# A change to a kernel

A Trainium2 kernel in Tile for eight cores. Each change is traced through the code before it is run; then its result is given, and at the end why.

## The inputs

From the reference program:

~~~python
D_MODEL = 1024
BATCH = 1
SEQ = 1024
DEPTH = 1
DEC_BATCH = 1
DEC_SEQ = 512
PAST_LEN = 128
GRID_W = 64
MIX_W = D_MODEL
HY_W = MIX_W // 2
ATT_W = MIX_W - HY_W
HEAD_DIM = 64
N_HEADS = ATT_W // HEAD_DIM
WIN_ROWS = 8
WIN_COLS = 16
SHORT_CONV = 3
POS_EMB_DIM = 33
POS_BANDS = (POS_EMB_DIM - 1) // 2
FILTER_HIDDEN = 64
FAST_DECAY_PCT = 0.3
SLOW_DECAY_PCT = 1.5
DECAY_TARGET = 1e-2
EPS = 1e-6
N_IN = 4 * HY_W + 4 * ATT_W
kernel_name = "hymba_hyena_natten_encoder"
_drawn_inputs = setup_float32
def setup_float32(seed: int = 0) -> dict:
    key = jax.random.key(0)
    ks = jax.random.split(key, 24)
    f32 = jnp.float32
    nrm = lambda k, shape, s: jax.random.normal(k, shape, f32) * s
    gain = lambda k, shape: 1.0 + 0.01 * jax.random.normal(k, shape, f32)
    return {
        "x_prompt": jax.random.normal(ks[0], (BATCH, SEQ, D_MODEL), f32),
        "x_sample": jax.random.normal(ks[1], (DEC_BATCH, DEC_SEQ, D_MODEL), f32),
        "norm_g": gain(ks[2], (DEPTH, D_MODEL)),
        "w_in": nrm(ks[3], (DEPTH, D_MODEL, N_IN), D_MODEL ** -0.5),
        "conv_w": nrm(ks[4], (DEPTH, SHORT_CONV, 3 * HY_W), SHORT_CONV ** -0.5),
        "conv_b": nrm(ks[5], (DEPTH, 3 * HY_W), 0.01),
        "f_w1": nrm(ks[6], (DEPTH, POS_EMB_DIM, FILTER_HIDDEN), POS_EMB_DIM ** -0.5),
        "f_b1": nrm(ks[7], (DEPTH, FILTER_HIDDEN), 0.1),
        "f_fr1": gain(ks[8], (DEPTH, FILTER_HIDDEN)),
        "f_w2": nrm(ks[9], (DEPTH, FILTER_HIDDEN, FILTER_HIDDEN), FILTER_HIDDEN ** -0.5),
        "f_b2": nrm(ks[10], (DEPTH, FILTER_HIDDEN), 0.1),
        "f_fr2": gain(ks[11], (DEPTH, FILTER_HIDDEN)),
        "f_w3": nrm(ks[12], (DEPTH, FILTER_HIDDEN, 2 * HY_W), FILTER_HIDDEN ** -0.5),
        "hy_bias": nrm(ks[13], (DEPTH, HY_W), 0.5),
        "qn_g": gain(ks[14], (DEPTH, HEAD_DIM)),
        "kn_g": gain(ks[15], (DEPTH, HEAD_DIM)),
        "rpb": nrm(ks[16], (DEPTH, N_HEADS, 2 * WIN_ROWS - 1, 2 * WIN_COLS - 1), 0.02),
        "on_hy": gain(ks[17], (DEPTH, HY_W)),
        "on_att": gain(ks[18], (DEPTH, ATT_W)),
        "w_out": nrm(ks[19], (DEPTH, MIX_W, D_MODEL), MIX_W ** -0.5),
    }
def setup_float32(seed=0):
    import zlib
    import numpy as np
    out = dict(_drawn_inputs(seed))
    spreads = {}
    factors = {'norm_g': 5.363,
     'conv_b': 23.715,
     'f_fr1': 8.0,
     'f_fr2': 8.0,
     'qn_g': 8.0,
     'kn_g': 8.0,
     'rpb': 31.664,
     'on_hy': 64.0,
     'on_att': 64.0}
    for name, (base, spread) in spreads.items():
        noise = np.random.default_rng([zlib.crc32(name.encode()), seed]).standard_normal(out[name].shape)
        drawn = base * np.exp(spread * noise) if base else spread * noise
        out[name] = __import__('jax').numpy.asarray(drawn.astype(out[name].dtype))
    for name, factor in factors.items():
        out[name] = (out[name] * factor).astype(out[name].dtype)
    return out
def setup_inputs():
    return {k: jnp.asarray(v).astype(jnp.bfloat16) for k, v in setup_float32(0).items()}
~~~

## The kernel

This version passes the check below. Parts that the changes do not touch are left out, as marked.

~~~python
import contextlib
import math
import ml_dtypes
import numpy as np
import concourse.bass as bass
from concourse import mybir
from concourse.libnrt import PhysicalAddress, get_dma_mask_from_physical, logical_to_physical_core_id
A = mybir.AluOpType
AF = mybir.ActivationFunctionType
BF, F16, F32, U16 = mybir.dt.bfloat16, mybir.dt.float16, mybir.dt.float32, mybir.dt.uint16
ET = mybir.EngineType
KB = [0, 8, 24, 32]
NEG = -1e30
EPS = 1e-6
MAGIC = 12582912.0
PI2 = 2.0 * math.pi
LNEXP = "natural_log_exp_and_others"
EXPT = "exp_and_others"
DBG = None
def input_shard_spec():
    return {}
def _dft(L):
    i = 2 * np.arange(L, dtype=np.int64) + 1
    ph = (np.outer(i, i) % (8 * L)) * (math.pi / (4 * L))
    return np.ascontiguousarray(np.cos(ph).reshape(L // 128, 128, L).transpose(1, 0, 2)).astype(np.float16)
def _zpos(L):
    t01 = np.linspace(0.0, 1.0, L)
    w = 2.0 * math.pi * np.arange(L) / L
    f = np.linspace(1e-4, 15, 16)
    z = np.concatenate([t01[:, None], np.cos(w[:, None] * f), -np.sin(w[:, None] * f)], 1)
    return np.concatenate([z, z[-1:]], 0)
CO = {}
def _consts():
    c = {}
    parts = []
    def add(nm, arr):
        a = np.ascontiguousarray(arr)
        full = np.zeros((128,) + a.shape[1:], a.dtype)
        full[:a.shape[0]] = a
        b = full.reshape(128, -1).view(np.uint16)
        o = sum(p.shape[1] for p in parts)
        CO[nm] = (o, b.shape[1])
        parts.append(b)
    h = np.float16
    add("id", np.eye(128, dtype=h))
    add("jj", np.eye(128, dtype=h)[::-1])
    add("id2", np.tile(np.eye(64, dtype=h), (2, 1)))
    add("bo", np.kron(np.eye(2), np.ones((64, 64))).astype(h))
    b2 = np.zeros((2, 32, 63, 2), h)
    for y in range(63):
        if 0 <= 46 - y < 31:
            for q in range(2):
                b2[q, 46 - y, y, q] = 1
    add("b2", b2.reshape(64, 126))
    w = np.zeros((4, 32, 63, 4), h)
    for x in range(63):
        if 0 <= x - 16 < 31:
            for k in range(4):
                w[k, x - 16, x, k] = 1
    add("ww", w.reshape(128, 252))
    ms = np.zeros((4, 16, 2, 32))
    mt = np.zeros((32, 4, 4, 16))
    for b in range(4):
        for qc in range(16):
            cs = min(max(16 * b + qc - 8, 0), 48)
            for kc in range(32):
                if not (cs <= KB[b] + kc < cs + 16):
                    ms[b, qc, :, kc] = NEG
                    mt[kc, :, b, qc] = NEG
    rs = np.zeros((4, 16, 2, 16))
    for q in range(2):
        for d in range(16):
            if not 3 <= d - q <= 10:
                rs[:, :, q, d] = NEG
    rt = np.zeros((32, 4, 12))
    for k in range(4):
        for d in range(12):
            if not 3 <= 11 - d + k <= 10:
                rt[:, k, d] = NEG
    bf = ml_dtypes.bfloat16
    add("ms", ms.reshape(128, 32).astype(bf))
    add("mt", mt.reshape(128, 64).astype(bf))
    add("rs", rs.reshape(128, 16).astype(bf))
    add("rt", rt.reshape(128, 12).astype(bf))
    cs = np.zeros((128, 12, 2), np.float32)
    dec = np.zeros((8, 128, 12, 128), np.float64)
    zc = np.zeros((33, 2, 770))
    deltas = np.abs(np.linspace(math.log(1e-2) / 1.5, math.log(1e-2) / 0.3, 1024))
    for L, g0, col in ((1024, 0, 0), (512, 8, 513)):
        n = L // 128
        th = math.pi * (2 * np.arange(L) + 1) / (4 * L)
        sg = (-1.0) ** np.arange(L)
        cs[:, g0:g0 + n, 0] = (np.cos(th) / L).reshape(n, 128).T
        cs[:, g0:g0 + n, 1] = (sg * np.sin(th) / L).reshape(n, 128).T
        t = np.linspace(0.0, 1.0, L)
        df = np.exp(-t[:, None] * deltas[None, 0:512])
        db = np.zeros((L, 512))
        db[:-1] = np.exp(-t[1:, None] * deltas[None, 512:])
        d = np.stack([df, db], 1).reshape(n, 128, 2, 8, 64).transpose(3, 1, 0, 2, 4)
        dec[:, :, g0:g0 + n] = d.reshape(8, 128, n, 128)
        z = _zpos(L)
        hl = L // 2
        for hh in range(2):
            zc[:, hh, col:col + hl + 1] = z[hh * hl:hh * hl + hl + 1].T
    add("cs", cs.reshape(128, 24))
    hi = zc.astype(np.float16)
    lo = (zc - hi.astype(np.float64)).astype(np.float16)
    c["zc"] = np.concatenate([hi, lo], 0)
    c["cst"] = np.ascontiguousarray(np.concatenate(parts, 1))
    c["dec"] = dec.astype(np.float16)
    c["m1"] = _dft(1024)
    c["m5"] = _dft(512)
    return c
def kernel(tc, ins, outs):
    nc = tc.nc
    C = {k: nc.inline_tensor(v, name="k_" + k) for k, v in _consts().items()}
    I = {k: v[0] for k, v in ins.items()}
    pid = nc.sync.partition_id()
    pidg = nc.gpsimd.partition_id()
    pida = nc.scalar.partition_id()
    dyn = lambda n: bass.ds(pid * n, n)
    V, P, S, T = nc.vector, nc.gpsimd, nc.scalar, nc.tensor
    dma = nc.sync.dma_start
    def dump(name, ap):
        if DBG is not None and name in DBG:
            dma(out=DBG[name][:], in_=ap)
    with tc.sbuf_pool(name="sb", bufs=1) as pool, tc.psum_pool(name="ps", bufs=8) as pp, \
            tc.manual_schedule(engines={ET.PE, ET.Activation}):
        cnt = [0]
        def ps():
            cnt[0] += 1
            return pp.tile([128, 512], F32, name=f"ps{cnt[0]}", tag="ps")
        def sb(name, shape, dt, tag=None):
            return pool.tile(shape, dt, name=name, tag=tag or name)
        gd = P.dma_start
        gdyn = lambda n: bass.ds(pidg * n, n)
        one = lambda ap: ap.unsqueeze(0)
        par = sb("par", [24, 64], BF)
# ... lines 139 to 150 left out
        wsrc = I["w_in"].rearrange("(k p) (s m) -> p k s m", p=128, s=8)
        def wload(*ss, eng=dma, i=pid):
            for s_ in ss:
                eng(out=wg[:, :, s_], in_=wsrc[:, :, s_, bass.ds(i * 64, 64)])
# ... lines 155 to 170 left out
        wload(6, 7)
        for i, nme in enumerate(["qn_g", "kn_g", "f_b1", "f_fr1", "f_b2", "f_fr2"]):
            gd(out=par[14 + i:15 + i, 0:64], in_=one(I[nme][:]))
        gd(out=rp4[:, 0, 0:31], in_=I["rpb"][bass.ds(pidg, 1), :, :].rearrange("a r o -> (a r) o"))
# ... lines 175 to 184 left out
        dma(out=hyb[:], in_=I["hy_bias"][dyn(64)].partition_broadcast(128))
        dec = sb("dec", [128, 12, 128], F16, "dec")
        dma(out=dec[:], in_=C["dec"][bass.ds(pid, 1)].rearrange("a p g c -> (a p) g c"))
        m5 = sb("m5", [128, 4, 512], F16)
        wo = sb("wo", [128, 8, 1024], BF)
        def cc_(nm, dt=F16):
            o, n = CO[nm]
            return cst[:, o:o + n].bitcast(dt)
        ident, jj, bo = cc_("id"), cc_("jj"), cc_("bo")
        id2 = cc_("id2")
        b2, ww = cc_("b2"), cc_("ww")
        cms, cmt, crs, crt = (cc_(n, BF) for n in ("ms", "mt", "rs", "rt"))
        cs = cc_("cs", F32).rearrange("p (g f) -> p g f", f=2)
        idb = sb("idb", [128, 128], BF)
        P.tensor_copy(out=idb[:], in_=ident)
        onesb = sb("onesb", [128, 128], BF)
        V.memset(onesb[:], 1.0)
        onesf = sb("onesf", [128, 128], F32)
        V.memset(onesf[:], 1.0)
        on2 = sb("on2", [128, 2], BF)
        V.memset(on2[:], 0.0)
        V.memset(on2[0:64, 0:1], 1.0)
        V.memset(on2[64:128, 1:2], 1.0)
        epst = sb("epst", [128, 1], F32)
        V.memset(epst[:], EPS)
# ... lines 210 to 212 left out
        V.tensor_copy(out=prm[:, 32:40], in_=png[:])
        def sin_layer(pa, pb, fr, frb, out):
            a = sb("fa_" + str(cnt[0]), [128, 770], F32, "fa")
            V.tensor_scalar(out=a[:, 0:512], in0=pa[:, 0:512], scalar1=fr, scalar2=frb, op0=A.mult, op1=A.add)
            V.tensor_scalar(out=a[:, 512:770], in0=pb[:, 0:258], scalar1=fr, scalar2=frb, op0=A.mult, op1=A.add)
            r = sb("fb_" + str(cnt[0]), [128, 770], F32, "fb")
            V.tensor_scalar(out=r[:], in0=a[:], scalar1=MAGIC, scalar2=-MAGIC, op0=A.add, op1=A.add)
            V.tensor_tensor(out=a[:], in0=a[:], in1=r[:], op=A.subtract)
            S.activation(out[:], a[:], AF.Sin, scale=6.283185)
        w16 = sb("w16", [128, 8, 512], F16, "w16")
        def wscale(eng, s0, n, ks=slice(0, 8)):
            if eng is S:
                for k in range(8):
                    S.activation(w16[:, k, 64 * s0:64 * (s0 + n)], wg[:, k, s0:s0 + n].rearrange("p s m -> p (s m)"), AF.Copy,
                                 scale=prm[:, 32 + k:33 + k])
            else:
                eng.tensor_tensor(out=w16[:, ks, 64 * s0:64 * (s0 + n)], in0=wg[:, ks, s0:s0 + n].rearrange("p k s m -> p k (s m)"),
                                  in1=prm[:, 32:40][:, ks].unsqueeze(2).to_broadcast([128, ks.stop - ks.start, 64 * n]), op=A.mult)
# ... lines 231 to 233 left out
        def by_tok(ap, ch):
            return ap.rearrange("p (r t) -> p r t", t=64 if ch == 2 else 128)
# ... lines 236 to 244 left out
        def token_rstd(dg):
# ... lines 246 to 250 left out
            with tc.collective(replica_groups=[list(range(8))], shared_outs=[rst[:]], sems=1) as cc:
                inc = cc.remote_dma_broadcast_einops(rst[:], mine[:], remote_sem=cc.sems[0], repeat="R p f -> S p R f")
                cc.wait_inc(cc.sems[0], inc, acquire=[rst[:]])
            del mine
            spq = tc.manual_schedule(engines={ET.SP})
            spq.__enter__()
            m1 = sb("m1", [128, 8, 1024], F16)
# ... lines 258 to 264 left out
        def rows(i):
            lo, hi = ((0, 128), (128, 192))[i]
            rv = (rsth[:, 0:512], rsth[:, 512:768])[i].rearrange("p (r t) -> p r t", r=4)
            for h in range(2):
                S.copy(out=rv[64 * h:64 * h + 64], in_=rst[64 * h:64 * h + 64, 4 * h:4 * h + 4, lo:hi])
        zv = sb("zv", [128, 1536], F16)
        qa, ka = sb("qa", [65, 4, 12, 16, 2], F16), sb("ka", [65, 4, 6, 32, 4], F16)
        vb = sb("vb", [64, 4, 6, 32, 4], F16)
        def zfull(s0, ch, ks=range(8), p=None):
            p = p or ps()
            for k in ks:
                T.matmul(p[:], lhsT=w16[:, k, 64 * s0:64 * s0 + 128], rhs=xT[:, k, 512 * ch:512 * ch + 512], start=(k == 0), stop=(k == 7))
            return p
        def z_evac(ch, p):
            z = sb(f"zqk{ch}", [128, 512], F16, f"zqk{ch % 2}")
            V.tensor_tensor(out=by_tok(z[:], ch), in0=by_tok(p[:], ch), in1=rch[ch], op=A.mult)
            return z
        def qk_sq(ch, z):
            sq = sb(f"sqk{ch}", [128, 512], F16, f"sqk{ch % 2}")
            S.activation(sq[:], z[:], AF.Square)
            return sq
        def v_blocks(ch):
            blocks(vb, zv[0:64, 512 * ch:512 * ch + 512], ch, S)
        def blocks(dst, src, ch, eng):
            for b in range(4):
                (S.copy if eng is S else eng.tensor_copy)(out=dst[0:64, b, 2 * ch:2 * ch + 2].rearrange("p t c r -> p t r c"),
                                in_=src.rearrange("p (t r c) -> p t r c", t=2, r=4)[:, :, :, KB[b]:KB[b] + 32])
        def qk_norm_mm(sq):
            p = ps()
            T.matmul(p[:], lhsT=bo, rhs=sq[:], start=True, stop=True)
            return p
        def qk_act(ch, p):
            l = sb(f"lqk{ch}", [128, 512], F32, "ln")
            S.activation(l[:], p[:], AF.Ln, scale=1.0 / 64, bias=epst[:])
            r = sb(f"rqk{ch}", [128, 512], F16, f"rqk{ch % 2}")
            S.activation(r[:], l[:], AF.Exp, scale=-0.5)
            return r
        def qk_mul(z, r):
            V.scalar_tensor_tensor(out=z[:], in0=z[:], scalar=gqk, in1=r[:], op0=A.mult, op1=A.mult)
        def q_blocks(ch, z):
            for b in range(4):
                S.copy(out=qa[0:64, b, 4 * ch:4 * ch + 4].rearrange("p m c r -> p m r c"),
                       in_=z[0:64, :].rearrange("p (m r c) -> p m r c", m=4, r=2)[:, :, :, 16 * b:16 * b + 16])
        def k_blocks(ch, z):
            blocks(ka, z[64:128, :], ch, V)
        def v_evac(ch, p):
            c = slice(512 * ch, 512 * ch + 512)
            V.tensor_tensor(out=by_tok(zv[:, c], ch), in0=by_tok(p[:], ch), in1=rch[ch], op=A.mult)
        zg = sb("zg", [128, 768], F16)
        def zhalf(s, base, n):
            p = ps()
            for k in range(8):
                for h in range(2):
                    T.matmul(p[64 * h:64 * h + 64, 0:n], lhsT=w16[:, k, 64 * s:64 * s + 64],
                             rhs=xT[:, k, base + h * n:base + h * n + n], start=(k == 0), stop=(k == 7))
            return p
        class Hy:
            def __init__(self, nm, base, n, r0):
                self.nm, self.base, self.n, self.r0 = nm, base, n, r0
                self.zp = sb("zp" + nm, [128, 3, n + 2], F16, "zp" + nm)
                P.memset(self.zp[0:64, :, 0:1], 0.0)
                P.memset(self.zp[64:128, :, n + 1:n + 2], 0.0)
                self.cv = sb("cv" + nm, [128, 3, n], F16)
            def gen(self, g):
                self.gen_a(g)
                if g < 3:
                    self.gen_b(g)
            def gen_a(self, g):
                self.post(g, zhalf(g, self.base, self.n))
            def post(self, g, p):
                n, zp, cv = self.n, self.zp, self.cv
                rs = rsth[:, self.r0:self.r0 + n]
                if g == 3:
                    V.tensor_tensor(out=zg[:, self.r0:self.r0 + n], in0=p[:, 0:n], in1=rs, op=A.mult)
                    return
                V.tensor_tensor(out=zp[:, g, 1:n + 1], in0=p[:, 0:n], in1=rs, op=A.mult)
                V.tensor_copy(out=zp[0:64, g, n + 1:n + 2], in_=zp[64:128, g, 1:2])
                V.tensor_copy(out=zp[64:128, g, 0:1], in_=zp[0:64, g, n:n + 1])
                (V if self.nm == "s" else P).tensor_scalar(out=cv[:, g], in0=zp[:, g, 1:n + 1], scalar1=cw(1, g), scalar2=cb(g),
                                                           op0=A.mult, op1=A.add)
                t0 = sb(f"t0{self.nm}{g}", [128, n], F16, "ct0")
                t2 = sb(f"t2{self.nm}{g}", [128, n], F16, f"ct2{g}")
                V.tensor_scalar(out=t2[:], in0=zp[:, g, 2:n + 2], scalar1=cw(2, g), scalar2=None, op0=A.mult)
                S.activation(t0[:], zp[:, g, 0:n], AF.Copy, scale=cw(0, g))
                (V if self.nm == "s" else P).tensor_tensor(out=cv[:, g], in0=cv[:, g], in1=t0[:], op=A.add)
                self.t2 = getattr(self, "t2", {})
                self.t2[g] = t2
            def gen_b(self, g):
                cv, t2 = self.cv, self.t2[g]
                V.tensor_tensor(out=cv[:, g], in0=cv[:, g], in1=t2[:], op=A.add)
            def u(self):
                self.ux = sb("u" + self.nm, [128, self.n], BF)
                V.tensor_tensor(out=self.ux[:], in0=self.cv[:, 1], in1=self.cv[:, 2], op=A.mult)
            def utr(self):
                n, nm, u = self.n, self.nm, self.ux
                nt = n // 128
                p = ps()
                pv = p[:].bitcast(BF)[:, 0:n].rearrange("p (j h c) -> p j h c", j=nt, h=2)
                for j in range(nt):
                    T.transpose(pv[:, j].rearrange("p h c -> p (h c)"), u[:, 128 * j:128 * j + 128], idb[:])
                uT = sb("uT" + nm, [128, 2 * nt, 64], BF)
                S.copy(out=uT[:].rearrange("p (h j) c -> p h j c", h=2), in_=pv.rearrange("p j h c -> p h j c"))
                self.uT = uT
            def urev(self):
                n, nm = self.n, self.nm
                nt = n // 64
                p = ps()
                T.matmul(p[:, 0:n], lhsT=jj, rhs=self.uT[:].rearrange("p j c -> p (j c)"), start=True, stop=True)
                ur = sb("ur" + nm, [128, nt, 64], BF)
                V.tensor_copy(out=ur[:], in_=p[:, 0:n].rearrange("p (j c) -> p j c", c=64)[:, ::-1, :])
                self.uR = ur
        class Kspec:
            def __init__(self, nm, g0, nt, M, L):
                self.nm, self.nt = nm, nt
                self.kk = kk = sb("kk" + nm, [128, 2, nt, 64], F16)
                for i, src in enumerate((hp[:, g0:g0 + nt], hmr[nm][:])):
                    p = ps()
                    for fb in range(nt):
                        for tt in range(nt):
                            T.matmul(p[:, 64 * fb:64 * fb + 64], lhsT=M[:, tt, 128 * fb:128 * fb + 128], rhs=src[:, tt, :],
                                     start=(tt == 0), stop=(tt == nt - 1))
                    S.copy(out=kk[:, i], in_=p[:, 0:64 * nt].rearrange("p (f c) -> p f c", f=nt))
                self.cc = cs[:, g0:g0 + nt, 0:1].to_broadcast([128, nt, 64])
                self.ss = cs[:, g0:g0 + nt, 1:2].to_broadcast([128, nt, 64])
                self.t = sb("kt" + nm, [128, 2, nt, 64], BF, "kt")
                self.kr, self.ks = sb("kr" + nm, [128, nt, 64], BF), sb("ks" + nm, [128, nt, 64], BF)
                self.hb = sb("hb" + nm, [128, 64], F32)
                S.activation(self.hb[:], hyb[:], AF.Copy, scale=1.0 / L)
            def real(self, E):
                kk, t, kr = self.kk, self.t, self.kr
                E.tensor_tensor(out=kr[:], in0=kk[:, 0], in1=self.cc, op=A.mult)
                E.tensor_tensor(out=t[:, 0], in0=kk[:, 1], in1=self.ss, op=A.mult)
                E.tensor_tensor(out=kr[:], in0=kr[:], in1=self.hb[:].unsqueeze(1).to_broadcast([128, self.nt, 64]), op=A.add)
                E.tensor_tensor(out=kr[:], in0=kr[:], in1=t[:, 0], op=A.add)
            def imag(self, E):
                kk, t, ks = self.kk, self.t, self.ks
                E.tensor_tensor(out=ks[:], in0=kk[:, 1], in1=self.cc, op=A.mult)
                E.tensor_tensor(out=t[:, 1], in0=kk[:, 0], in1=self.ss, op=A.mult)
                E.tensor_tensor(out=ks[:], in0=ks[:], in1=t[:, 1], op=A.subtract)
        def fwd(nm, nt, M, hy, kr, mid=None):
            U = sb("U" + nm, [128, 2, nt, 64], BF, "U")
            for i, src in enumerate((hy.uT, hy.uR)):
                if i == 1 and mid:
                    mid()
                p = ps()
                for fb in range(nt):
                    for tt in range(nt):
                        T.matmul(p[:, 64 * fb:64 * fb + 64], lhsT=M[:, tt, 128 * fb:128 * fb + 128], rhs=src[:, tt, :],
                                 start=(tt == 0), stop=(tt == nt - 1))
                S.copy(out=U[:, i], in_=p[:, 0:64 * nt].rearrange("p (f c) -> p f c", f=nt))
            m = sb("mm" + nm, [128, 4, nt, 64], BF, "mm")
            V.tensor_tensor(out=m[:, 0], in0=U[:, 0], in1=kr.kr[:], op=A.mult)
            V.tensor_tensor(out=m[:, 2], in0=U[:, 0], in1=kr.ks[:], op=A.mult)
            V.tensor_tensor(out=m[:, 1], in0=U[:, 1], in1=kr.ks[:], op=A.mult)
            Y = sb("Y" + nm, [128, 2, nt, 64], BF, "Y")
            V.tensor_tensor(out=Y[:, 0], in0=m[:, 0], in1=m[:, 1], op=A.subtract)
            V.tensor_tensor(out=m[:, 3], in0=U[:, 1], in1=kr.kr[:], op=A.mult)
            V.tensor_tensor(out=Y[:, 1], in0=m[:, 2], in1=m[:, 3], op=A.add)
            return Y
        def inv(nt, M, Y, mid=None):
            n = nt * 64
            L = 2 * n
            p = ps()
            for i in range(2):
                if i == 1 and mid:
                    mid()
                for fb in range(nt):
                    for h in range(2):
                        rhs = M[:, fb, n * h:n * h + n] if i == 0 else (M[:, fb, L - 1 - n * h:L - 1 - n * h - n:-1] if h == 0 else M[:, fb, n - 1::-1])
                        T.matmul(p[64 * h:64 * h + 64, 0:n], lhsT=Y[:, i, fb, :], rhs=rhs,
                                 start=(i == 0 and fb == 0), stop=(i == 1 and fb == nt - 1))
            return p
        fl = lambda ap: ap.rearrange("p a b c -> p (a b c)")
        ya = sb("ya", [128, 1536], BF)
        yav = ya[:].rearrange("p (m r b c) -> p b m c r", r=2, b=4, c=16)
        class Att:
            def __init__(self, nm, row0, rows, tiles):
# ... lines 442 to 447 left out
                P.memset(self.va[:, :, 0:64], 1.0)
            def smax(self, ms):
                for m in ms:
                    inter = self.rows == 16 and 2 <= m <= 5
                    t0, t1 = (0, 2) if m < 2 or self.rows == 8 else ((0, 3) if m < 4 else ((1, 4) if m < 6 else (2, 4)))
                    n = 4 * (t1 - t0)
                    p = ps()
                    for b in range(4):
                        for kr in range(4):
                            pass
                        o = p[32 * b:32 * b + 32, 0:32 * n].rearrange("p (c t r) -> p t c r", c=32, r=4)
                        T.matmul(o, lhsT=qa[0:64, b, self.m0 + m].rearrange("p c r -> p (c r)"),
                                 rhs=ka[0:64, b, self.T0 + t0:self.T0 + t1], start=True, stop=True, tile_position=(0, 32 * b))
                    d0 = 4 * t0 - 2 * m + 7
                    V.tensor_tensor_reduce(out=self.jk[:, 0:32 * n].rearrange("p (c s) -> p c s", c=32), in0=p[:, 0:32 * n].rearrange("p (c s) -> p c s", c=32),
                                           in1=(bSi if inter else bS)[:, :, d0:d0 + n], scale=1.0, scalar=-3e38, op0=A.add, op1=A.max, accum_out=self.mx[:, m:m + 1])
            def vtr(self):
                p = ps()
                pv = p[:].bitcast(F16)[:, 0:4 * self.nT * 64].rearrange("p (t c) -> p t c", c=64)
                for t in range(self.nT):
                    for b in range(4):
                        T.transpose(pv[:, 4 * t + b, :], vb[:, b, self.T0 + t].rearrange("p c r -> p (c r)"), ident[0:64, 0:64])
                S.copy(out=self.va[:, :, 64:128], in_=pv)
            def negmax(self):
                self.mn = sb("mn" + self.nm, [128, self.np], F16)
                V.tensor_scalar(out=self.mn[:], in0=self.mx[:], scalar1=-1.0, scalar2=None, op0=A.mult)
            def rowmax(self):
                mn = self.mn
                idq = ident.rearrange("p (b x) -> p b x", b=4)
# ... lines 477 to 483 left out
            def probs(self):
# ... lines 485 to 498 left out
                for grp in groups:
                    p = ps()
                    o = 0
                    for b, gi in grp:
                        for Ti, off, ra, rb, segs in base[gi]:
# ... lines 504 to 506 left out
                            for sa, se, intr in segs:
                                D = (sa - 4 * Ti + 4) // 2
# ... lines 509 to 516 left out
                    else:
                        S.activation(self.pt[:, b:b + 2, :], p[:, 0:o].rearrange("p (b c) -> p b c", b=2), AF.Exp)
            def pv(self):
                bpb = 2 if self.rows > 8 else 4
                w = 16 * self.rows
                self.pvp = []
                for b0 in range(0, 4, bpb):
                    p = ps()
                    for b in range(b0, b0 + bpb):
                        o = w * (b - b0)
                        seq = [(1, 0, 12), (0, 0, 8), (3, 8, 16), (2, 4, 16)] if self.rows > 8 else [(0, 0, 8), (1, 0, 8)]
                        for i, (Ti, ra, rb) in enumerate(seq):
                            off, _ = self.ofs[Ti]
                            T.matmul(p[:, o + 16 * ra:o + 16 * rb], lhsT=self.va[:, 4 * Ti + b, :], rhs=self.pt[:, b, off:off + 16 * (rb - ra)],
                                     start=(b == b0 and i == 0), stop=(b == b0 + bpb - 1 and i == len(seq) - 1), skip_group_check=True)
                    self.pvp.append(p)
            def fin(self):
                bpb = 2 if self.rows > 8 else 4
                w = 16 * self.rows
                lden = sb("ld" + self.nm, [128, 4 * w], F32, {"p": "fa", "s": "fb"}[self.nm])
                for i, b0 in enumerate(range(0, 4, bpb)):
                    p = self.pvp[i]
                    ld = lden[64:128, w * b0:w * b0 + 512]
                    S.activation(ld, p[0:64, :], AF.Ln)
                    S.activation(ld, ld, AF.Exp, scale=-1.0)
                    for b in range(b0, b0 + bpb):
                        o = w * (b - b0)
                        V.tensor_tensor(out=yav[64:128, b, self.m0:self.m0 + self.np],
                                        in0=p[64:128, o:o + w].rearrange("p (m c r) -> p m c r", c=16, r=2),
                                        in1=lden[64:128, w * b:w * b + w].rearrange("p (m c r) -> p m c r", c=16, r=2), op=A.mult)
        sgv, sgh = sb("sgv", [128, 1536], BF), sb("sgh", [128, 768], BF)
        def gate(dst, src, sc):
            S.activation(dst, src, AF.Tanh, scale=0.5)
            P.tensor_scalar(out=dst, in0=dst, scalar1=sc, scalar2=sc, op0=A.mult, op1=A.add)
            P.tensor_tensor(out=dst, in0=dst, in1=src, op=A.mult)
        grp8 = [list(range(8))]
        class Tail:
            def __init__(self, nm, n, c0, tok0, tk):
                self.nm, self.n, self.c0, self.tok0, self.tk = nm, n, c0, tok0, tk
                self.snd = sb("snd" + nm, [128, 8, tk + 2], BF, {"p": "dec", "s": None}[nm])
                self.rcv = sb("rcv" + nm, [128, 8, tk + 2], BF, {"p": "hd", "s": None}[nm])
                V.memset(self.snd[:, :, tk:tk + 2], 0.0)
            def hy(self, pY, cv, mid=None):
                n, nm, tk, c0, snd = self.n, self.nm, self.tk, self.c0, self.snd
                yh = sb("yh" + nm, [128, n], BF)
                V.tensor_tensor(out=yh[:], in0=pY[:, 0:n], in1=cv[:, 0], op=A.mult)
                if mid:
                    mid()
                for h in range(2):
                    V.tensor_tensor(out=snd[0:64, 4 * h:4 * h + 4, 0:tk], in0=yh[64 * h:64 * h + 64, :].rearrange("p (s t) -> p s t", t=tk),
                                    in1=sgh[64 * h:64 * h + 64, c0:c0 + n].rearrange("p (s t) -> p s t", t=tk), op=A.mult)
                self.sqh = sb("sqh" + nm, [128, n], BF)
                S.activation(self.sqh[:], yh[:], AF.Square)
            def att_sq(self):
                tok0, L = self.tok0, 2 * self.n
                self.sqa = sb("sqa" + self.nm, [128, L], BF)
                S.activation(self.sqa[64:128, :], ya[64:128, tok0:tok0 + L], AF.Square)
            def att_snd(self):
                tk, tok0, L, snd = self.tk, self.tok0, 2 * self.n, self.snd
                V.tensor_tensor(out=snd[64:128, :, 0:tk], in0=ya[64:128, tok0:tok0 + L].rearrange("p (s t) -> p s t", t=tk),
                                in1=sgv[64:128, tok0:tok0 + L].rearrange("p (s t) -> p s t", t=tk), op=A.mult)
            def ssq(self):
                tk, snd = self.tk, self.snd
                p = ps()
                nb = self.n // tk
                pq = p[:, 0:16].rearrange("p (h j f) -> p h j f", h=2, f=2)
                for j in range(nb):
                    T.matmul(pq[0:tk, :, j, 0], lhsT=self.sqh[:, tk * j:tk * j + tk], rhs=on2[:], start=True, stop=True)
                for s in range(8):
                    T.matmul(p[0:tk, 2 * s + 1:2 * s + 2], lhsT=self.sqa[64:128, tk * s:tk * s + tk], rhs=onesb[64:128, 0:1], start=True, stop=True)
                pqs = p[0:tk, 0:16].rearrange("p (s f) -> p s f", f=2)
                V.tensor_copy(out=snd[0:tk, :, tk:tk + 2], in_=pqs)
            def a2a(self, cc, rv):
                inc = cc.remote_dma_broadcast_einops(self.rcv[:], self.snd[:], remote_sem=rv, rearrange="R p S f -> S p R f")
                cc.wait_inc(rv, inc, acquire=[self.rcv[:]])
            def rs(self):
                tk = self.tk
                self.ss = ss = sb("ss" + self.nm, [128, 2], F32)
                V.tensor_reduce(out=ss[0:tk], in_=self.rcv[0:tk, :, tk:tk + 2].rearrange("p r f -> p f r"), axis=mybir.AxisListType.X, op=A.add)
                if tk == 64:
                    V.tensor_copy(out=ss[64:128], in_=ss[0:64])
            def rsqrt(self):
                ss = self.ss
                S.activation(ss[:], ss[:], AF.Ln, scale=1.0 / 512, bias=epst[:])
                S.activation(ss[:], ss[:], AF.Exp, scale=-0.5)
# ... lines 602 to 611 left out
            def proj_v(self, q, i, res):
                c = slice(256 * q, 256 * q + 256)
                t = self.tmp[:, c]
                V.scalar_tensor_tensor(out=res if i else t, in0=self.pp[q][i][:, 0:256], scalar=self.ss[:, i:i + 1],
                                       in1=t if i else xn[:, c], op0=A.mult, op1=A.add)
                if i:
                    del self.pp[q]
            def proj_s(self, q, res):
# ... lines 620 to 630 left out
                V.scalar_tensor_tensor(out=res, in0=pa_[:, 0:w], scalar=ss[:, 1:2], in1=tmp[:], op0=A.mult, op1=A.add)
        def gather(cc, rv, al, local, sent=()):
            for arm in tc.SwitchCoreId([ET.Pool], n=512):
                rank = arm.logical % 8
# ... lines 635 to 637 left out
                if rank == 0:
                    cc.wait_inc(rv, sum(bin(m).count("1") for m in masks[1:]), acquire=[al[:, 1:8]])
                else:
                    to = PhysicalAddress.from_phys(phys[0], node_id=arm.node_id_4)
                    cc.remote_dma(al[:, rank], al[:, 0], remote_sem=rv, pid=to.pnc, routing_id=to.rid, dma_engine_mask=masks[rank],
                                  local_sem=local)
                    if sent:
                        cc.wait_inc(local, len(sent) * bin(masks[rank]).count("1"), acquire_for_writing=[a[:, 0] for a in sent],
                                    block_collective=True)
        def store(pairs):
            for i in tc.Switch({ET.SP: pid}, 8):
                if i == 0:
                    for o, a in pairs:
                        dma(out=o, in_=a)
        def warm(n):
            p = ps()
            for i in range(n):
                T.matmul(p[:], lhsT=ident, rhs=wo[:, 0, 0:512], start=True, stop=True)
# ... lines 656 to 667 left out
        V.tensor_copy(out=rp4[:, 1:4], in_=rp4[:, 0:1].to_broadcast([15, 3, 32]))
# ... lines 669 to 677 left out
        V.tensor_copy(out=prm[:, 0:24], in_=pt2[:, 0:24])
# ... lines 679 to 684 left out
        m1 = token_rstd(dg)
# ... lines 686 to 689 left out
        V.tensor_scalar(out=px[:, 1:2], in0=prm[:, 17:18], scalar1=1.0 / PI2, scalar2=None, op0=A.mult)
        V.tensor_scalar(out=px[:, 3:4], in0=prm[:, 19:20], scalar1=1.0 / PI2, scalar2=None, op0=A.mult)
        V.tensor_tensor(out=px[:, 2:3], in0=px[:, 1:2], in1=prm[:, 16:17], op=A.mult)
        V.tensor_tensor(out=px[:, 4:5], in0=px[:, 3:4], in1=prm[:, 18:19], op=A.mult)
        V.tensor_scalar(out=px[0:64, 0:1], in0=prm[0:64, 14:15], scalar1=0.125, scalar2=None, op0=A.mult)
        V.tensor_copy(out=px[64:128, 0:1], in_=prm[64:128, 15:16])
        V.tensor_scalar(out=px[:, 5:7], in0=prm[:, 12:14], scalar1=0.5, scalar2=None, op0=A.mult)
# ... lines 697 to 713 left out
        S.copy(out=sS[:], in_=pS[:])
        S.copy(out=sT[:], in_=pT_[:, 0:384])
        P.tensor_tensor(out=bS[:], in0=sS[:].rearrange("p (k d) -> p k d", k=32), in1=cms.unsqueeze(2).to_broadcast([128, 32, 16]), op=A.add)
        P.tensor_tensor(out=bSi[:], in0=bS[:], in1=crs.unsqueeze(1).to_broadcast([128, 32, 16]), op=A.add)
        tv = sT[:].rearrange("p (e d q) -> p d e q", e=32, q=2)
        for b in range(4):
            e0 = 16 * b - KB[b]
            P.tensor_tensor(out=bT[:, b], in0=tv[:, :, e0:e0 + 16, :],
                            in1=cmt[:, 16 * b:16 * b + 16].unsqueeze(1).unsqueeze(3).to_broadcast([128, 6, 16, 2]), op=A.add)
            P.tensor_tensor(out=bTi[:, b], in0=bT[:, b], in1=crt.rearrange("p (d q) -> p d q", q=2).unsqueeze(2).to_broadcast([128, 6, 16, 2]), op=A.add)
        pa, pb = ps(), ps()
        for pz, c0, n in ((pa, 0, 512), (pb, 512, 258)):
            T.matmul(pz[:, 0:n], lhsT=w2b[:], rhs=h1[:, c0:c0 + n], start=True, stop=True)
        h2 = sb("h2", [128, 770], F16, "h2")
        sin_layer(pa, pb, px[:, 3:4], px[:, 4:5], h2)
        wscale(P, 3, 1)
        S.preload_act_table_set(LNEXP)
        pz60 = zfull(6, 0)
        pz61 = zfull(6, 1)
        HP = Hy("p", 0, 512, 0)
        AP_ = Att("p", 0, 16, [[(0, 8, [(0, 4, False), (4, 8, True)]), (0, 12, [(0, 4, False), (4, 12, True)])],
                               [(4, 16, [(4, 12, True), (12, 16, False)]), (8, 16, [(8, 12, True), (12, 16, False)])]])
        AS = Att("s", 16, 8, [[(0, 8, [(0, 8, False)]), (0, 8, [(0, 8, False)])]])
        z0 = z_evac(0, pz40)
        rows(0)
        q0 = qk_sq(0, z0)
        z1 = z_evac(1, pz41)
        q1 = qk_sq(1, z1)
        v_evac(0, pz60)
        v_evac(1, pz61)
        HP.gen_a(1)
        hd = sb("hd", [128, 12, 128], F16, "hd")
        for g0, ng in ((0, 4), (4, 4), (8, 2), (10, 2)):
            p = ps()
            for i in range(ng):
                g = g0 + i
                h = g // 4 if g < 8 else (g - 8) // 2
                c0 = (g % 4) * 128 if g < 8 else 513 + (g % 2) * 128
                hs = slice(64 * h, 64 * h + 64)
                for uu in range(2):
                    T.matmul(p[:, 128 * i + 64 * uu:128 * i + 64 * uu + 64], lhsT=h2[hs, c0 + uu:c0 + uu + 128],
                             rhs=w3[hs, uu, :], start=True, stop=True)
            V.tensor_tensor(out=hd[:, g0:g0 + ng], in0=p[:, 0:128 * ng].rearrange("p (g c) -> p g c", g=ng), in1=dec[:, g0:g0 + ng], op=A.mult)
        n0 = qk_norm_mm(q0)
        n1 = qk_norm_mm(q1)
        k0 = qk_act(0, n0)
        k1 = qk_act(1, n1)
        wscale(S, 0, 1)
        hp, hm = sb("hp", [128, 12, 64], F16, "h1h"), sb("hm", [128, 12, 64], F16, "h1l")
        V.tensor_tensor(out=hm[:], in0=hd[:, :, 0:64], in1=hd[:, :, 64:128], op=A.subtract)
        V.tensor_tensor(out=hp[:], in0=hd[:, :, 0:64], in1=hd[:, :, 64:128], op=A.add)
        ph2 = zhalf(2, 0, 512)
        hmr = {}
        for nm, g0, nt in (("p", 0, 8), ("s", 8, 4)):
            p = ps()
            T.matmul(p[:, 0:64 * nt], lhsT=jj, rhs=hm[:, g0:g0 + nt].rearrange("p g c -> p (g c)"), start=True, stop=True)
            hmr[nm] = sb("hmr" + nm, [128, nt, 64], F16)
            S.copy(out=hmr[nm][:], in_=p[:, 0:64 * nt].rearrange("p (g c) -> p g c", c=64)[:, ::-1, :])
        qk_mul(z0, k0)
        HP.post(2, ph2)
        q_blocks(0, z0)
        k_blocks(0, z0)
        HP.gen_b(1)
        HP.gen_a(0)
        qk_mul(z1, k1)
        q_blocks(1, z1)
        v_blocks(0)
        HP.gen_b(2)
        HP.u()
        k_blocks(1, z1)
        v_blocks(1)
        HS = Hy("s", 1024, 256, 512)
        TP = Tail("p", 512, 0, 0, 128)
        TS = Tail("s", 256, 512, 1024, 64)
        KP = Kspec("p", 0, 8, m1, 1024)
        KP.real(P)
        KP.imag(P)
        HP.utr()
        AP_.smax(range(0, 4))
        AP_.vtr()
        AP_.smax(range(4, 8))
        HP.gen_b(0)
        AP_.negmax()
        HP.urev()
        rows(1)
        KS = Kspec("s", 8, 4, m5, 512)
        KS.real(P)
        KS.imag(P)
        p = zfull(4, 2)
        z2 = z_evac(2, p)
        AP_.rowmax()
        q2 = qk_sq(2, z2)
        p = zfull(6, 2)
        v_evac(2, p)
        n2 = qk_norm_mm(q2)
        r2 = qk_act(2, n2)
        AP_.probs()
        qk_mul(z2, r2)
        HS.gen(1)
        k_blocks(2, z2)
        q_blocks(2, z2)
        v_blocks(2)
        S.preload_act_table_set(EXPT)
        HP.gen(3)
        HS.gen(3)
        HS.gen(2)
        def gate_v(ch):
            gate(sgv[64:128, 512 * ch:512 * ch + 512], zv[64:128, 512 * ch:512 * ch + 512], px[64:128, 6:7])
        def gate_h(c0, n):
            gate(sgh[:, c0:c0 + n], zg[:, c0:c0 + n], px[:, 5:6])
        def gates():
            gate_v(0)
            gate_v(1)
            gate_h(0, 512)
            AS.smax(range(4))
            AS.negmax()
        YP = fwd("p", 8, m1, HP, KP, gates)
        gate_v(2)
        gate_h(512, 256)
        S.preload_act_table_set(LNEXP)
        AS.vtr()
        AP_.pv()
        HS.u()
        AP_.fin()
        pYP = inv(8, m1, YP, AS.rowmax)
        ph0 = zhalf(0, 1024, 256)
        TP.att_sq()
        TP.att_snd()
        HS.utr()
        TP.hy(pYP, HP.cv)
        AS.probs()
        alp = [sb(f"alp{h}", [128, 2, 8, 256], BF, ("m1", "wg")[h]) for h in range(2)]
        alq = [alp[q // 2][:, q % 2] for q in range(4)]
        als = [sb(f"als{h}", [128, 8, 256], BF, ("fa", "vap")[h]) for h in range(2)]
        cst_ = contextlib.ExitStack()
        cc = cst_.enter_context(tc.collective(replica_groups=grp8, sems=9, shared_outs=[
            TP.rcv[:], TS.rcv[:], alp[0][:], alp[1][:], als[0][:], als[1][:]]))
        sem = cc.sems
        TP.ssq()
        TP.a2a(cc, sem[0])
        HS.urev()
        HS.post(0, ph0)
        TP.rs()
        YS = fwd("s", 4, m5, HS, KS)
        TP.rsqrt()
        AS.pv()
        local = sem[8]
        so = outs[1][0].rearrange("(r p) d -> p r d", p=64)
        po = outs[0][0].rearrange("(r p) d -> p r d", p=128)
        stores = [(po[:, :, 256 * q:256 * q + 256], alq[q]) for q in range(4)]
        def proj_fin(q):
            TP.proj_v(q, 0, 0)
            TP.proj_v(q, 1, alq[q][:, 0])
            gather(cc, sem[2 + q], alq[q], local)
        TP.proj_mm(0)
        proj_fin(0)
# ... lines 870 to 893 left out
~~~

## The check

Each version is built for the chip and then run in the instruction-level simulator with its race detector on. The run must end, and the outputs must be finite and agree with the reference within bounds. A version can fail by a data race, a semaphore race, a deadlock, NaN or inf, wrong values, a read of memory that it has not written, or a refusal by the build. The simulator fills memory that was never written with NaN and refuses most reads of bytes that still belong to an earlier tile. Tile gives a tile its slot at its first write; tiles of one tag take their slots in the order in which the code first writes them, while other ready work may be reordered; a deadlock over slots is found when the kernel is built.

## Change 1, to the kernel above

~~~diff
--- before.py
+++ after.py
@@ -19,8 +19,10 @@
 DBG = None
 def input_shard_spec():
     return {}
+def _order(L):
+    return np.concatenate([np.arange(0, L, 2), np.arange(1, L, 2)]) if L == 1024 else np.arange(L)
 def _dft(L):
-    i = 2 * np.arange(L, dtype=np.int64) + 1
+    i = 2 * _order(L).astype(np.int64) + 1
     ph = (np.outer(i, i) % (8 * L)) * (math.pi / (4 * L))
     return np.ascontiguousarray(np.cos(ph).reshape(L // 128, 128, L).transpose(1, 0, 2)).astype(np.float16)
 def _zpos(L):
@@ -82,7 +84,7 @@
     add("mt", mt.reshape(128, 64).astype(bf))
     add("rs", rs.reshape(128, 16).astype(bf))
     add("rt", rt.reshape(128, 12).astype(bf))
-    cs = np.zeros((128, 12, 2), np.float32)
+    cs = np.zeros((128, 12, 4), np.float32)
     dec = np.zeros((8, 128, 12, 128), np.float64)
     zc = np.zeros((33, 2, 770))
     deltas = np.abs(np.linspace(math.log(1e-2) / 1.5, math.log(1e-2) / 0.3, 1024))
@@ -90,19 +92,21 @@
         n = L // 128
         th = math.pi * (2 * np.arange(L) + 1) / (4 * L)
         sg = (-1.0) ** np.arange(L)
-        cs[:, g0:g0 + n, 0] = (np.cos(th) / L).reshape(n, 128).T
-        cs[:, g0:g0 + n, 1] = (sg * np.sin(th) / L).reshape(n, 128).T
+        o = _order(L)
+        al = sg if L == 1024 else np.ones(L)
+        for k, f in enumerate((np.cos(th), sg * np.sin(th), al * np.cos(th), al * sg * np.sin(th))):
+            cs[:, g0:g0 + n, k] = (f / L)[o].reshape(n, 128).T
         t = np.linspace(0.0, 1.0, L)
         df = np.exp(-t[:, None] * deltas[None, 0:512])
         db = np.zeros((L, 512))
         db[:-1] = np.exp(-t[1:, None] * deltas[None, 512:])
-        d = np.stack([df, db], 1).reshape(n, 128, 2, 8, 64).transpose(3, 1, 0, 2, 4)
+        d = np.stack([df, db], 1)[o].reshape(n, 128, 2, 8, 64).transpose(3, 1, 0, 2, 4)
         dec[:, :, g0:g0 + n] = d.reshape(8, 128, n, 128)
         z = _zpos(L)
         hl = L // 2
         for hh in range(2):
             zc[:, hh, col:col + hl + 1] = z[hh * hl:hh * hl + hl + 1].T
-    add("cs", cs.reshape(128, 24))
+    add("cs", cs.reshape(128, 48))
     hi = zc.astype(np.float16)
     lo = (zc - hi.astype(np.float64)).astype(np.float16)
     c["zc"] = np.concatenate([hi, lo], 0)
@@ -194,7 +198,7 @@
         id2 = cc_("id2")
         b2, ww = cc_("b2"), cc_("ww")
         cms, cmt, crs, crt = (cc_(n, BF) for n in ("ms", "mt", "rs", "rt"))
-        cs = cc_("cs", F32).rearrange("p (g f) -> p g f", f=2)
+        cs = cc_("cs", F32).rearrange("p (g f) -> p g f", f=4)
         idb = sb("idb", [128, 128], BF)
         P.tensor_copy(out=idb[:], in_=ident)
         onesb = sb("onesb", [128, 128], BF)
@@ -360,10 +364,13 @@
                 nt = n // 128
                 p = ps()
                 pv = p[:].bitcast(BF)[:, 0:n].rearrange("p (j h c) -> p j h c", j=nt, h=2)
+                uT = sb("uT" + nm, [128, 2 * nt, 64], BF)
                 for j in range(nt):
-                    T.transpose(pv[:, j].rearrange("p h c -> p (h c)"), u[:, 128 * j:128 * j + 128], idb[:])
-                uT = sb("uT" + nm, [128, 2 * nt, 64], BF)
-                S.copy(out=uT[:].rearrange("p (h j) c -> p h j c", h=2), in_=pv.rearrange("p j h c -> p h j c"))
+                    src = u[:, 256 * (j % 2) + j // 2:256 * (j % 2) + j // 2 + 255:2] if nt == 4 else u[:, 128 * j:128 * j + 128]
+                    T.transpose(pv[:, j].rearrange("p h c -> p (h c)"), src, idb[:])
+                for q in range(nt // 2):
+                    S.copy(out=uT[:, 4 * q:4 * q + 4].rearrange("p (h j) c -> p h j c", h=2),
+                           in_=pv[:, 2 * q:2 * q + 2].rearrange("p j h c -> p h j c"))
                 self.uT = uT
             def urev(self):
                 n, nm = self.n, self.nm
@@ -384,22 +391,21 @@
                             T.matmul(p[:, 64 * fb:64 * fb + 64], lhsT=M[:, tt, 128 * fb:128 * fb + 128], rhs=src[:, tt, :],
                                      start=(tt == 0), stop=(tt == nt - 1))
                     S.copy(out=kk[:, i], in_=p[:, 0:64 * nt].rearrange("p (f c) -> p f c", f=nt))
-                self.cc = cs[:, g0:g0 + nt, 0:1].to_broadcast([128, nt, 64])
-                self.ss = cs[:, g0:g0 + nt, 1:2].to_broadcast([128, nt, 64])
+                self.tr = [cs[:, g0:g0 + nt, k:k + 1].to_broadcast([128, nt, 64]) for k in range(4)]
                 self.t = sb("kt" + nm, [128, 2, nt, 64], BF, "kt")
                 self.kr, self.ks = sb("kr" + nm, [128, nt, 64], BF), sb("ks" + nm, [128, nt, 64], BF)
                 self.hb = sb("hb" + nm, [128, 64], F32)
                 S.activation(self.hb[:], hyb[:], AF.Copy, scale=1.0 / L)
             def real(self, E):
                 kk, t, kr = self.kk, self.t, self.kr
-                E.tensor_tensor(out=kr[:], in0=kk[:, 0], in1=self.cc, op=A.mult)
-                E.tensor_tensor(out=t[:, 0], in0=kk[:, 1], in1=self.ss, op=A.mult)
+                E.tensor_tensor(out=kr[:], in0=kk[:, 0], in1=self.tr[0], op=A.mult)
+                E.tensor_tensor(out=t[:, 0], in0=kk[:, 1], in1=self.tr[1], op=A.mult)
                 E.tensor_tensor(out=kr[:], in0=kr[:], in1=self.hb[:].unsqueeze(1).to_broadcast([128, self.nt, 64]), op=A.add)
                 E.tensor_tensor(out=kr[:], in0=kr[:], in1=t[:, 0], op=A.add)
             def imag(self, E):
                 kk, t, ks = self.kk, self.t, self.ks
-                E.tensor_tensor(out=ks[:], in0=kk[:, 1], in1=self.cc, op=A.mult)
-                E.tensor_tensor(out=t[:, 1], in0=kk[:, 0], in1=self.ss, op=A.mult)
+                E.tensor_tensor(out=ks[:], in0=kk[:, 1], in1=self.tr[2], op=A.mult)
+                E.tensor_tensor(out=t[:, 1], in0=kk[:, 0], in1=self.tr[3], op=A.mult)
                 E.tensor_tensor(out=ks[:], in0=ks[:], in1=t[:, 1], op=A.subtract)
         def fwd(nm, nt, M, hy, kr, mid=None):
             U = sb("U" + nm, [128, 2, nt, 64], BF, "U")
@@ -421,6 +427,55 @@
             V.tensor_tensor(out=m[:, 3], in0=U[:, 1], in1=kr.kr[:], op=A.mult)
             V.tensor_tensor(out=Y[:, 1], in0=m[:, 2], in1=m[:, 3], op=A.add)
             return Y
+        class Long:
+            def flip(self, src):
+                p = ps()
+                T.matmul(p[:], lhsT=jj, rhs=src.rearrange("p f c -> p (f c)"), start=True, stop=True)
+                return p[:].rearrange("p (f c) -> p f c", c=64)[:, ::-1, :]
+            def half(self, uT, q):
+                p = ps()
+                for fb in range(8):
+                    for tt in range(4):
+                        T.matmul(p[:, 64 * fb:64 * fb + 64], lhsT=m1[:, 4 * q + tt, 128 * fb:128 * fb + 128], rhs=uT[:, 4 * q + tt, :],
+                                 start=(tt == 0), stop=(tt == 3))
+                return p[:].rearrange("p (f c) -> p f c", c=64)
+            def fwd(self, uT):
+                e = self.half(uT, 0)
+                self.e = sb("Ue", [128, 8, 64], F32, "U")
+                S.copy(out=self.e[:], in_=e)
+                self.o = self.half(uT, 1)
+                self.d = sb("Ud", [128, 8, 64], BF)
+                V.tensor_tensor(out=self.d[:], in0=self.e[:], in1=self.o, op=A.subtract)
+            def prod(self, K):
+                self.us = self.flip(self.d[:])
+                self.K = K
+                self.m = m = sb("mmp", [128, 4, 8, 64], BF, "mm")
+                uc = sb("Uc", [128, 8, 64], BF)
+                V.tensor_tensor(out=uc[:], in0=self.e[:], in1=self.o, op=A.add)
+                del self.o
+                V.tensor_tensor(out=m[:, 2], in0=uc[:], in1=K.ks[:], op=A.mult)
+                V.tensor_tensor(out=m[:, 3], in0=self.us, in1=K.kr[:], op=A.mult)
+                V.tensor_tensor(out=self.d[:], in0=m[:, 2], in1=m[:, 3], op=A.add)
+                V.tensor_tensor(out=m[:, 0], in0=uc[:], in1=K.kr[:], op=A.mult)
+            def comb(self):
+                ys = self.flip(self.d[:])
+                m = self.m
+                V.tensor_tensor(out=m[:, 1], in0=self.us, in1=self.K.ks[:], op=A.mult)
+                del self.us
+                V.tensor_tensor(out=m[:, 0], in0=m[:, 0], in1=m[:, 1], op=A.subtract)
+                self.y = sb("Yp", [128, 2, 8, 64], BF, "Y")
+                V.tensor_tensor(out=self.y[:, 0], in0=m[:, 0], in1=ys, op=A.add)
+                V.tensor_tensor(out=self.y[:, 1], in0=m[:, 0], in1=ys, op=A.subtract)
+            def inv(self, mid):
+                p = ps()
+                for q in range(2):
+                    if q:
+                        mid()
+                    for fb in range(8):
+                        for h in range(2):
+                            T.matmul(p[64 * h:64 * h + 64, 256 * q:256 * q + 256], lhsT=self.y[:, q, fb, :],
+                                     rhs=m1[:, fb, 512 * q + 256 * h:512 * q + 256 * h + 256], start=(fb == 0), stop=(fb == 7))
+                return p[:].rearrange("p (q a) -> p a q", q=2)
         def inv(nt, M, Y, mid=None):
             n = nt * 64
             L = 2 * n
@@ -559,7 +614,11 @@
             def hy(self, pY, cv, mid=None):
                 n, nm, tk, c0, snd = self.n, self.nm, self.tk, self.c0, self.snd
                 yh = sb("yh" + nm, [128, n], BF)
-                V.tensor_tensor(out=yh[:], in0=pY[:, 0:n], in1=cv[:, 0], op=A.mult)
+                if nm == "p":
+                    V.tensor_tensor(out=yh[:].rearrange("p (a q) -> p a q", q=2), in0=pY,
+                                    in1=cv[:, 0].rearrange("p (a q) -> p a q", q=2), op=A.mult)
+                else:
+                    V.tensor_tensor(out=yh[:], in0=pY[:, 0:n], in1=cv[:, 0], op=A.mult)
                 if mid:
                     mid()
                 for h in range(2):
@@ -747,11 +806,11 @@
             p = ps()
             for i in range(ng):
                 g = g0 + i
-                h = g // 4 if g < 8 else (g - 8) // 2
-                c0 = (g % 4) * 128 if g < 8 else 513 + (g % 2) * 128
+                h = (g // 2) % 2 if g < 8 else (g - 8) // 2
+                c0, st = (256 * (g % 2) + g // 4, 2) if g < 8 else (513 + (g % 2) * 128, 1)
                 hs = slice(64 * h, 64 * h + 64)
                 for uu in range(2):
-                    T.matmul(p[:, 128 * i + 64 * uu:128 * i + 64 * uu + 64], lhsT=h2[hs, c0 + uu:c0 + uu + 128],
+                    T.matmul(p[:, 128 * i + 64 * uu:128 * i + 64 * uu + 64], lhsT=h2[hs, c0 + uu:c0 + uu + 127 * st + 1:st],
                              rhs=w3[hs, uu, :], start=True, stop=True)
             V.tensor_tensor(out=hd[:, g0:g0 + ng], in0=p[:, 0:128 * ng].rearrange("p (g c) -> p g c", g=ng), in1=dec[:, g0:g0 + ng], op=A.mult)
         n0 = qk_norm_mm(q0)
@@ -794,7 +853,6 @@
         AP_.smax(range(4, 8))
         HP.gen_b(0)
         AP_.negmax()
-        HP.urev()
         rows(1)
         KS = Kspec("s", 8, 4, m5, 512)
         KS.real(P)
@@ -816,26 +874,30 @@
         S.preload_act_table_set(EXPT)
         HP.gen(3)
         HS.gen(3)
-        HS.gen(2)
         def gate_v(ch):
             gate(sgv[64:128, 512 * ch:512 * ch + 512], zv[64:128, 512 * ch:512 * ch + 512], px[64:128, 6:7])
         def gate_h(c0, n):
             gate(sgh[:, c0:c0 + n], zg[:, c0:c0 + n], px[:, 5:6])
-        def gates():
-            gate_v(0)
-            gate_v(1)
-            gate_h(0, 512)
-            AS.smax(range(4))
-            AS.negmax()
-        YP = fwd("p", 8, m1, HP, KP, gates)
+        LP = Long()
+        LP.fwd(HP.uT)
+        gate_v(0)
+        gate_v(1)
+        gate_h(0, 512)
+        AP_.pv()
+        LP.prod(KP)
         gate_v(2)
         gate_h(512, 256)
         S.preload_act_table_set(LNEXP)
+        ph2 = zhalf(2, 1024, 256)
         AS.vtr()
-        AP_.pv()
+        LP.comb()
+        AS.smax(range(4))
+        AS.negmax()
+        HS.post(2, ph2)
+        HS.gen_b(2)
         HS.u()
         AP_.fin()
-        pYP = inv(8, m1, YP, AS.rowmax)
+        pYP = LP.inv(AS.rowmax)
         ph0 = zhalf(0, 1024, 256)
         TP.att_sq()
         TP.att_snd()
~~~

### Trace

1. Hunks in order.
 - `_order`/`_dft`: for L = 1024 both axes of `m1` become even indices, then odd ones; `m5` keeps its order.
 - `cs`: 2 factors become 4 (+96 B per partition in `cst`), rows taken through `[o]`; `dec` is taken through `[o]`.
 - `utr`: strided transposes for nt == 4, split evacuation.
 - `Kspec`: `self.tr[0..3]` replaces `cc`/`ss`.
 - `Long`: new tiles `Ue` (tag U), `Ud`, `Uc`, `mmp` (tag mm), `Yp` (tag Y); PSUM tiles for e, o, two flips and the inverse.
 - `Tail.hy`: interleaved view for "p".
 - `hd` loop: step 2 in `h2`.
 - Schedule: `HP.urev` goes, `HS.gen(2)` is split and moved, `AP_.pv` moves earlier, `AS.smax`/`negmax` move later.

2. Does the `cs` view match its table? The array is (128,12,4), added as 48 fp32, and viewed with `f=4`. It is the last `add`, so no other offset moves. The width of the `cst` tile and its load are left out, so they are not judged. For L = 512, `al` is ones, giving tr[2] = tr[0] and tr[3] = tr[1]: the sample spectrum is unchanged.

3. Does `hd` follow the new time order? Block g must hold times o[128g+p]. For g=0 this is 0,2..254: h=0, c0=0, st=2. For g=3, times 768..1022: h=(3//2)%2=1, c0=256. For g=4, times 1,3..255: h=0, c0=1. For g=7: h=1, c0=257; with uu=1 the slice is 258:513:2, 128 columns ending at 512. The p section of `zc` fills columns 0 to 512, and `h2` has 770, so no read passes the section. `dec` uses the same `[o]`. For g ≥ 8, st=1 gives the old slice.

4. Does reversing blocks with `jj` still reverse time? Position a < 512 holds 2a; position 1023-a holds 2(511-a)+1 = 1023-2a = L-1-o[a]. Reversal commutes with the order, so `hmr["p"]` stays valid and `kk` comes out with permuted frequency, matching `[o]` in `cs`.

5. `utr`, p: n=512, nt=4. j=0 takes 0:255:2, j=1 256:511:2, j=2 1:256:2, j=3 257:512:2, each 128 columns inside `ux`. The copy gives uT[4q+2h+j'] = pv[2q+j', h]: block 0 is even times of half 0 from 0, block 1 from 256, block 2 even times of half 1, block 4 odd times of half 0. This equals step 3's order. For s, nt=2 gives one copy over uT[:,0:4], as before. Both copies write different columns, so uT is fully written. The stride of two elements is within the column steps that the Trainium skill allows even for fast weight load.

6. Is the algebra right? Put θ = π(2k+1)(2t+1)/(4L). Reversing k turns cos θ into (-1)^t sin θ. `e` sums even times, `o` odd ones, so `uc`=e+o is the cosine transform and d=e-o at k is the sine transform S at L-1-k. The flip makes `us`=S. The old U1 was sg·S. Old Y0 = U0·kr-U1·ks becomes uc·kr-us·(sg·ks), and tr[2], tr[3] carry exactly that sg into `K.ks`. Old Y1 is sg·(uc·ks'+us·kr), so D=`m[:,2]+m[:,3]`. The inverse needs Σcos·Y0+Σsin·D; reversing k makes the second term (-1)^t Σcos·D[L-1-k]. Even times therefore use m0+ys, odd ones m0-ys, as `y[:,0]` and `y[:,1]` have it. Signs close.

7. `inv`: for q, h the rhs columns 512q+256h to +256 are times 512h+2j+q. Output goes to rows 64h, columns 256q+j; the view "p (q a) -> p a q" gives local time 2a+q, and `yh` and `cv[:, 0]` are split "(a q)". Shapes are all [128,256,2].

8. Could q=1's `start` destroy q=0's sum? `first_mm` clears bits of the whole 2 KiB bank on the written quadrants, not data. All q=0 matmuls precede it on PE, and matmuls complete in program order by the Trainium skill's TensorE page. The bits lost belong to a finished group; q=1 uses other columns. The two h values use different quadrants, so their starts do not meet. In `half`, each fb group finishes before the next starts.

9. Operands. Vector reads: e (SBUF fp32) with o (PSUM); us with kr or ks; m0 with ys. One PSUM tensor each, within the PSUM page's limit. All outputs are SBUF, so the narrow-write rule is not met. Flip multiplies fp16 `jj` with bf16, the operand pair `urev` used; the result is 512 fp32, one bank. A matmul against a permutation adds no rounding error to bf16 values. e stays fp32, so the subtraction loses nothing before its bf16 rounding; the extra roundings of D and y are of the same kind as the old Y. The cost against the bounds cannot be computed, but no large amplification appears.

10. Is `Ud` reused too early? First V writes e-o, PE flips it, then V writes m2+m3, which needs `us` itself, so the flip has finished by data dependence. The second flip reads the new data. `m[:,0]` is written at the end of `prod`, updated in place element for element in `comb`, then read.

11. Slots. `Ue` is 2048 B, the old U size; mm and Y keep their sizes. `Us` follows the last read of `Ue`. Growth is 1024+1024+96 minus 1024 for `urp`, about 1.1 KiB; the total cannot be formed.

12. PSUM deadlock? In order: e, o, two pv tiles, us, ph2, vtr, ys, four smax tiles. e leaves by the ACT copy; o by `uc`; vtr by ACT; us and ys by `comb`. Long holders during smax are the two pv tiles and ph2, so five banks can serve. Suppose instead strict rotation: the third smax tile would need the first pv bank, released by `AP_.fin`. ACT reaches its Ln after the vtr copy and `t0`; `t0` reads `zp`, which V writes from ph2 in `HS.post`, behind the smax reductions in code order, so under that supposition a cycle closes if V keeps code order. Without that supposition five banks can serve, so no cycle.

13. Moved reads. `AP_.pv` needs `pt` and `va`, both written before by `probs` and `vtr`. `AS.rowmax`, run inside `inv`, follows `AS.negmax`. `HS.u` follows `HS.gen(1)`, `HS.post(2)` and `gen_b(2)`. `HS.post`'s Copy is not a transcendental. `HP.uR` is read only by the old p `fwd`, which is gone; `HS.urev` remains. `m1` is read last in `LP.inv`, before `alp0` takes its tag. The name `m1` in `Long` resolves to the kernel's local, set by `m1 = token_rstd(dg)` before the first call.

14. Weighing: order, reversal, signs, banks and slots all close. The riskiest access is the interleaved inverse, closed by `return p[:].rearrange("p (q a) -> p a q", q=2)` with columns 512q+256h. Remaining doubt lies in the hidden `cst` load, the SBUF margin and the added bf16 roundings. A pass is the forecast.

Verdict before the run: it passes the check (chance of passing: 84 in 100).

### Result

The version failed with a data race.

~~~text
concourse.bass_interp.WorkerRaceCondition: Worker process crashed during simulation: 1 (exit code 1), 2 (exit code 1), 3 (exit code 1), 4 (exit code 1), 5 (exit code 1), 6 (exit code 1), 7 (exit code 1)
Worker 1 raised bass_rust.PsumBankConflict: PSUM bank conflict (core 0): PE WRITE(ps16_571) and the earlier PE WRITE(ps16_571) both use PSUM bank 3, partitions 0-31, and nothing orders them: the earlier instruction is PE instruction #483 and engine PE is only synchronized with PE instructions through #411. PSUM collision: two Tensor Engine matmuls from different row tiles (stationary operands at SBUF partitions 0 and 64, tiling mode 64x128) write the same PSUM bank quadrant (partitions 0-127 and 0-127) without ordering. The PE array runs different row tiles of one tiling mode concurrently; on  [cut]
Prior Instruction I-575 :  PE Matmult out=[dt.float32@ps16_571_set+192:[[512, 128], [1, 64]]] in=[dt.bfloat16@w3_149_set+64:[[128, 64], [1, 64]], dt.float16@h2_492_set+257:[[770, 64], [2, 128]]] start_tensor_calc=True stop_tensor_calc=True tile_size=(64, 128) tile_position=(0, 0) ldweights=False  layer=timed_kernel
Current Instruction I-576 :  PE Matmult wait:S[DMAHW5_88]>=48 out=[dt.float32@ps16_571_set+256:[[512, 128], [1, 64]]] in=[dt.bfloat16@w3_149_set+8192:[[128, 64], [1, 64]], dt.float16@h2_492_set+49280:[[770, 64], [2, 128]]] start_tensor_calc=True stop_tensor_calc=True tile_size=(64, 128) tile_position=(64, 0) ldweights=False  layer=timed_kernel
Prior Instruction Traceback:
File "kernel.py", line 813, in kernel
T.matmul(p[:, 128 * i + 64 * uu:128 * i + 64 * uu + 64], lhsT=h2[hs, c0 + uu:c0 + uu + 127 * st + 1:st],
~~~

## Trying a fix

The message, cut after "on", names two PE writes to ps16_571. I-575 writes offset 192 = 128*1+64 from h2 offset 257: g=1, uu=1, partitions 0-63. I-576 writes offset 256 = 128*2 from h2 offset 49280 = 64*770: g=2, uu=0, partitions 64-127. These are row tiles 0 and 64, and queue order does not order them in one bank. Before the change h was g//4, constant within tuples (0, 4) and (4, 4). The line `h = (g // 2) % 2 if g < 8 else (g - 8) // 2` makes h switch inside both, while the grouping stayed. The new time order needs that h, so the tuples must be regrouped: one PSUM tile per pair with constant h. Pairs 8,9 and 10,11 already comply. The new `Long` matmuls all use 128 stationary partitions and have no such slip.

~~~diff
--- before.py
+++ after.py
@@ -803,5 +803,5 @@
         HP.gen_a(1)
         hd = sb("hd", [128, 12, 128], F16, "hd")
-        for g0, ng in ((0, 4), (4, 4), (8, 2), (10, 2)):
+        for g0, ng in ((0, 2), (2, 2), (4, 2), (6, 2), (8, 2), (10, 2)):
             p = ps()
             for i in range(ng):
~~~

Each pair g0, g0+1 now has one h, so a bank receives one row tile until its product leaves through V. The hd and dec slices still cover blocks 0 to 11 once. Two more PSUM tiles join the rotation of eight; each is released by a product that needs no later PE work, so no cycle appears. SBUF is unchanged. The main remaining risk is a numerical or ordering fault later in `Long`, which the stopped run never reached. Chance of passing: 83 in 100.

The patched version passed the check.

The run confirms that one `h` per PSUM tile clears the collision and that the rest of change 1 meets the bounds in the simulator; the patched version was not run on a chip. It cures the fault and keeps all of the change. It gives up the four-block products: six tiles and six V products replace four. "the tuples must be regrouped: one PSUM tile per pair" is too strong: blocks 0, 1, 4, 5 share h=0 and could share a tile.

## Why change 1 failed

The PSUM page of the Trainium skill decides the case: different row tiles may not write one bank at the same time, disjoint columns do not help, and software must keep them apart.

The hazard is not only the simulator's: the page reports a measured error 1004 for such writes at four or more fp32 columns per matmul; these have 64. This kernel on a chip: not run.

The trace in hindsight. Step 1 described this hunk only as "step 2 in `h2`" and left out the new `h`. What step 3 states holds, but it left out the deciding test. It worked out "h=0" for g=0 and "h=(3//2)%2=1" for g=3, both in the group (0, 4), yet tested only time order and column bounds. It never asked which PE row tile `hs = slice(64 * h, 64 * h + 64)` selects or which bank the group shares. Writing h for g = 0 to 3 as 0, 0, 1, 1 beside the single `p = ps()` per group would have shown it.

Step 8 tested two `h` values in one bank, but for `inv`, where h moves the output partitions and so the quadrants; that case is sound and does not carry over to `hd`. Its words "matmuls complete in program order" would not have cleared `hd` either, since matmuls of different row tiles run at the same time. Step 14's "banks" among what closes was therefore unfounded, and its "riskiest access", the interleaved inverse, was not where the fault lay. Its other doubts, the `cst` load, the SBUF margin and the added roundings, did not stop the patched version from passing.

To carry over. When a change alters which operand partitions a matmul contracts over, list the row tile of each matmul that writes one PSUM bank; unordered writes from two row tiles into the same quadrants can collide even at disjoint columns.
